# A change to a kernel

A Trainium2 kernel in Tile. Each change is traced through the code before it is run; then its result is given, and at the end why.

## The inputs

From the reference program:

~~~python
D_MODEL = 2048
BATCH = 1
SEQ = 128
DEPTH = 2
DEC_BATCH = 1
DEC_SEQ = 128
PAST_LEN = 128
GRID_W = 64
HEAD_DIM = 128
NA_HEADS = 4
GQA_Q_HEADS = 8
GQA_KV_HEADS = 2
GQA_GROUP = GQA_Q_HEADS // GQA_KV_HEADS
DIFF_HEADS = 4
DIFF_QK_DIM = HEAD_DIM // 2
NA_KH = 8
NA_KW = 16
NA_QC = NA_KW
NA_CB = 2 * NA_KW
Q_BLOCK = 128
D_FF = 4 * D_MODEL
ROPE_THETA = 10000.0
EPS = 1e-6
N_MOD = 6
NEG_BIG = -1e30
NA_W = NA_HEADS * HEAD_DIM
GQA_QW = GQA_Q_HEADS * HEAD_DIM
GQA_KVW = GQA_KV_HEADS * HEAD_DIM
DIFF_W = DIFF_HEADS * HEAD_DIM
D_IN = 3 * NA_W + GQA_QW + 2 * GQA_KVW + 3 * DIFF_W
D_MIX = NA_W + GQA_QW + DIFF_W
IN_SPLITS = (NA_W, 2 * NA_W, 3 * NA_W,
             3 * NA_W + GQA_QW,
             3 * NA_W + GQA_QW + GQA_KVW,
             3 * NA_W + GQA_QW + 2 * GQA_KVW,
             3 * NA_W + GQA_QW + 2 * GQA_KVW + DIFF_W,
             3 * NA_W + GQA_QW + 2 * GQA_KVW + 2 * DIFF_W)
kernel_name = "hybrid_diffusion_prefix_trunk_step"
~~~

The reference program's inputs, by name, type and shape:

~~~text
x_prompt: float32 [1, 128, 2048]
x_sample: float32 [1, 128, 2048]
c: float32 [1, 2048]
cache_na_k: float32 [1, 2, 128, 4, 128]
cache_na_v: float32 [1, 2, 128, 4, 128]
cache_gqa_k: float32 [1, 2, 128, 2, 128]
cache_gqa_v: float32 [1, 2, 128, 2, 128]
cache_diff_k: float32 [1, 2, 128, 4, 128]
cache_diff_v: float32 [1, 2, 128, 4, 128]
c_ctx: float32 [2048]
w_ada: float32 [2, 2048, 12288]
b_ada: float32 [2, 12288]
norm_g: float32 [2, 4, 2048]
w_in: float32 [2, 2048, 4608]
w_out: float32 [2, 2048, 2048]
na_rpb: float32 [2, 4, 15, 31]
gqa_q_g: float32 [2, 128]
gqa_k_g: float32 [2, 128]
diff_lam: float32 [2, 4, 64]
diff_g: float32 [2, 128]
w_up: float32 [2, 2048, 8192]
w_down: float32 [2, 8192, 2048]
~~~

## The kernel

This version passes the check below. Parts that the changes do not touch are left out, as marked.

~~~python
import math
from contextlib import ExitStack
import numpy as np
import concourse.bass as bass
import concourse.tile as tile
from concourse import mybir
from concourse._compat import with_exitstack
F32 = mybir.dt.float32
F32R = mybir.dt.float32r
FP8 = mybir.dt.float8e5
AF = mybir.ActivationFunctionType
ALU = mybir.AluOpType
AX = mybir.AxisListType
PSUM = bass.MemoryType.PSUM
DRAM = bass.MemoryType.DRAM
L = 2
D = 2048
P = 128
KT = D // P
EPS = 1e-6
NEG = -1e30
NRAW = 5
NW = 3
NTMP = 3
NB = 4
NACC = 4
TAIL = 4
OPERANDS = ("big", "XT0", "XT1", "XT2", "XT3", "stg", "tmp")
G_A, G_M = [(2, b) for b in range(4)], [(5, b) for b in range(4)]
M_A = [(i, f) for f in range(4) for i in range(2)]
M_M = [(3 + i, f) for f in range(4) for i in range(2)]
DV_BLOCKS = [G_M, M_A + M_M[:4] + G_A[:3] + G_M]
PE_BLOCKS = [M_A[2:] + G_A + M_M, M_M[4:] + G_A[3:]]
C_ID, C_GC, C_GS, C_DC, C_DS, C_MK, C_END = 0, 128, 256, 384, 448, 512, 576
# ... lines 35 to 38 left out
    for half, co, so in ((32, C_GC, C_GS), (16, C_DC, C_DS)):
# ... lines 40 to 53 left out
@with_exitstack
def trunk(ctx: ExitStack, tc: tile.TileContext, I, O):
    nc = tc.nc
    pe, act, dve, pool = nc.tensor, nc.scalar, nc.vector, nc.gpsimd
    lead = ctx.enter_context(tc.tile_pool(name="lead", bufs=1))
    wp = ctx.enter_context(tc.tile_pool(name="wp", bufs=1))
    op = ctx.enter_context(tc.tile_pool(name="op", bufs=1))
    const = ctx.enter_context(tc.tile_pool(name="const", bufs=1))
    sp = ctx.enter_context(tc.tile_pool(name="sp", bufs=1))
    ps = ctx.enter_context(tc.tile_pool(name="ps", bufs=1, space=PSUM))
    dp = ctx.enter_context(tc.tile_pool(name="dp", bufs=1, space=DRAM))
    def sb(shape, tag, bufs=1, dt=F32):
        pl = op if tag in OPERANDS else sp
        return pl.tile(shape, dt, tag=tag, bufs=bufs, name=tag)
    def psm():
        return ps.tile([P, 512], F32, tag="m", bufs=7 - NACC, name="m")
    cs = const.tile([P, C_END], F32, name="cs")
# ... lines 71 to 73 left out
    sT = const.tile([P, KT, 34], F32, name="sT")
    baT = const.tile([P, L, 96], F32, name="baT")
    ngT = lead.tile([P, L, 4, KT], F32, name="ngT")
    hf = const.tile([P, 8], F32, name="hf")
    mods = [[(lead if 4 * l + i < 3 else const).tile([P, KT, 2], F32, name=f"mod{l}_{i}") for i in range(4)]
            for l in range(L)]
    biasB = const.tile([P, 4, P], F32, name="biasB")
    bcs = const.tile([P, 3, P], F32, name="bcs")
    lam = const.tile([P, 1], F32, name="lam")
    ssA = [const.tile([P, 2, 4], F32, name=f"ssA{i}") for i in range(2)]
    st1 = const.tile([P, 16], F32, name="st1")
    def rstd(out, ss, n, width):
        dve.tensor_scalar(out, ss, 1.0 / n, EPS, ALU.mult, ALU.add)
        pool.tensor_tensor(out, out, hf[:, 0:width], ALU.pow)
    def behind(inst, first):
        if first is not None:
            tc.add_manual_dep(inst.ins, first.ins.name,
                              mybir.DependencyInfo(mybir.DependencyClass.NoSync, mybir.DependencyReason.DATA),
                              reason="issue order")
    mark = {"pt": None, "res": None, "xt": None}
    def tr(out, in_):
        pe.transpose(out, in_, ident)
    def startup():
        for s in range(2):
            x[s] = sb([P, D], "big", 5)
            nc.sync.dma_start(x[s], xd[s])
        cT = sb([P, 2, KT], "cT")
        nc.scalar.dma_start(cT, I["cT"])
        nc.scalar.dma_start(cs, I["consts"])
        nc.scalar.dma_start(baT, I["baT"])
        nc.scalar.dma_start(ngT, I["ngT"])
        dve.memset(sT, 0.0)
        dve.memset(hf, -0.5)
        for v in range(2):
            act.activation(sT[:, :, 2 + v], cT[:, v, :], AF.Silu)
    ada_live = {}
    def ada_mm(l, blks, t, kq, raw, half=None):
        w = 512 if half is None else 256
        if (t, kq) == (0, 0):
            ada_live["ps"] = ps.tile([P, 512], F32, tag="ada", bufs=1, name="ada")
        pa = ada_live["ps"]
        end = t == len(blks) - 1 and kq == 3
        for g in range(4):
            pe.matmul(pa[32 * g:32 * g + 32, 0:w], sT[:, 4 * kq + g, 2 - 2 * t:34 - 2 * t], raw[:, g * w:(g + 1) * w],
                      start=((t, kq) == (0, 0)), stop=end, tile_position=(0, 32 * g))
        if end:
            pt = sb([P, 512], "pt")
            mark["pt"] = act.activation(pt[:, 0:w], pa[:, 0:w], AF.Copy)
            fast.append(ada_post(l, blks, pt, 0 if half is None else 2 * half, w // P))
    gates = [const.tile([P, 2, KT], F32, name=f"gate{w}") for w in range(2)]
    made = set()
    gate_d = {}
    def ada_post(l, blks, pt, j0, nj):
        yield
        m = psm()
        for j in range(nj):
            tr(m[:, j * P:(j + 1) * P], pt[:, j * P:(j + 1) * P])
        yield
        nv = 2 * len(blks)
        red = st1[:, 0:nv * nj].rearrange("p (j v) -> p j v", v=nv)
        dve.tensor_reduce(red, m[:, 0:nj * P].rearrange("p (j g c) -> p j c g", g=4, c=32)[:, :, 0:nv, :], AX.X,
                          ALU.add)
        for t, (sec, blk) in enumerate(blks):
            r = red[:, :, 2 * t:2 * t + 2]
            if sec in (2, 5):
                gate_fin(l, sec, blk, r)
            else:
                mod_fin(l, sec, blk, r, j0, nj)
    def mod_fin(l, sec, blk, red, j0=0, nj=4):
        w = 0 if sec < 3 else 1
        is_sc = sec in (1, 4)
        dst = mods[l][2 * w + (0 if is_sc else 1)]
        k0, k1 = 4 * blk + j0, 4 * blk + j0 + nj
# ... lines 147 to 154 left out
    sB = [const.tile([P, D], F32, name=f"sB{v}") for v in range(2)]
    sB_d = dp.tile([2, D], F32, name="silu")
    dv_live = {}
    def load_sb():
        for v in range(2):
            nc.sync.dma_start(sB[v], I["crow"][v:v + 1, :].to_broadcast([P, D]))
        for v in range(2):
            act.activation(sB[v], sB[v], AF.Silu)
            nc.sync.dma_start(sB_d[v:v + 1, :], sB[v][0:1, :])
    def reload_sb():
        for v in range(2):
            nc.sync.dma_start(sB[v], sB_d[v:v + 1, :].to_broadcast([P, D]))
# ... lines 167 to 185 left out
        k0 = 4 * blk
# ... lines 187 to 193 left out
    def gate_rows(l, w):
# ... lines 195 to 200 left out
        gate_d[l, w] = dp.tile([2, D], F32, tag="gd", bufs=2, name="gd")
        nc.sync.dma_start(gate_d[l, w].rearrange("v (k p) -> (v k) p", p=P), t)
    def load_gates(l, w, rows, c):
        for v in range(2):
            nc.sync.dma_start(rows[v][:, c], gate_d[l, w][v:v + 1, c].to_broadcast([P, c.stop - c.start]))
    XT = [None] * 4
    xr = [None, None]
    nt = [None]
    def new_xt():
        for f in range(4):
            XT[f] = sb([P, 4, 2, 256], f"XT{f}", dt=F32R)
    def make_xt(l, w, f, j0=0, j1=4):
        scl, sh = mods[l][2 * w], mods[l][2 * w + 1]
        c, cn = slice(512 * f + P * j0, 512 * f + P * j1), slice(P * j0, P * j1)
        for s in range(2):
            r = xr[s][:, s:s + 1]
            xn, t = nt[0][:, 2 * s], nt[0][:, 2 * s + 1]
            if s == 0:
                dve.tensor_scalar(xn[:, cn], x[s][:, c], r, None, ALU.mult)
            else:
                act.activation(xn[:, cn], x[s][:, c], AF.Copy, scale=r)
            m = psm()
            for j in range(j0, j1):
                tr(m[:, j * P:(j + 1) * P], xn[:, j * P:(j + 1) * P])
            step = 2 if f == 0 else 4
            for j in range(j0, j1):
                k = 4 * f + j
                jc = slice(j * P, (j + 1) * P)
                if s == 0:
                    dve.tensor_scalar(t[:, jc], m[:, jc], scl[:, k, s:s + 1], sh[:, k, s:s + 1], ALU.mult, ALU.add)
                else:
                    act.activation(t[:, jc], m[:, jc], AF.Identity, bias=sh[:, k, s:s + 1], scale=scl[:, k, s:s + 1])
                if (j + 1) % step == 0:
                    i = j + 1 - step
                    tv = t[:, i * P:(j + 1) * P].rearrange("p (j q) -> p j q", j=step)
                    hi = XT[f][:, i:j + 1, 0, s * P:(s + 1) * P]
                    act.activation(hi, tv, AF.Copy)
                    lo = dve.tensor_tensor(XT[f][:, i:j + 1, 1, s * P:(s + 1) * P], tv, hi.bitcast(F32), ALU.subtract)
        mark["xt"] = lo
    def pre_norm_first():
        nt[0] = sb([P, 4, 512], "big", 5)
        for s in range(2):
            r = st2()
            ss2 = st2()
            for n in range(4):
                j = sb([P, 512], "tmp", NTMP)
                act.activation(j, x[s][:, 512 * n:512 * n + 512], AF.Square, accum_out=ss2[:, n:n + 1])
            dve.tensor_reduce(r[:, s:s + 1], ss2[:, 0:4], AX.X, ALU.add)
            rstd(r[:, s:s + 1], r[:, s:s + 1], D, 1)
            xr[s] = r
    def st2():
        return sb([P, 8], "st2", 8)
    def store_x():
        for s in range(2):
            xd[s] = dp.tile([P, D], F32, tag="xd", bufs=4, name="xd")
            nc.sync.dma_start(xd[s], x[s])
    def load_x():
        for s in range(2):
            x[s] = sb([P, D], "stg", 4)
            nc.sync.dma_start(x[s], xd[s])
    def residual(rows, ss, last, s):
        if not last and s == 0:
            nt[0] = sb([P, 4, 512], "big", 5)
        r = st2()
        dve.tensor_reduce(r[:, 0:1], ss[:, s, :], AX.X, ALU.add)
        rstd(r[:, 0:1], r[:, 0:1], D, 1)
        ss2 = st2()
        for n in range(4):
            c = slice(n * 512, (n + 1) * 512)
            u = dve.scalar_tensor_tensor(x[s][:, c], rows[s][:, c], r[:, 0:1], x[s][:, c], ALU.mult, ALU.add)
            if last:
                nc.sync.dma_start(O["yp" if s == 0 else "ys"][:, c], x[s][:, c])
            else:
                q = act.activation(rows[s][:, c], x[s][:, c], AF.Square, accum_out=ss2[:, n:n + 1])
                if s == 1 and n == 2:
                    behind(q, mark["pt"])
        if s == 0:
            mark["res"] = u
        if not last:
            xr[s] = st2()
            dve.tensor_reduce(xr[s][:, s:s + 1], ss2[:, 0:4], AX.X, ALU.add)
            rstd(xr[s][:, s:s + 1], xr[s][:, s:s + 1], D, 1)
    class Group:
        def __init__(self, ntile, nk, lhs, done, seg=None):
            self.n, self.nk, self.lhs, self.done = ntile, nk, lhs, done
            self.segs = [0, nk] if seg is None else seg
            self.acc = None
            self.q = self.cnt = 0
        def run(self, steps):
            if self.acc is None:
                self.acc = [[ps.tile([P, 512], F32, tag="acc", bufs=NACC, name="acc") for _ in range(self.n)]
                            for _ in range(2)]
            q, i0 = self.q, self.cnt - self.segs[self.q]
            seg = self.segs[q + 1] - self.segs[q]
            end = i0 + len(steps) == seg
            for s in range(2):
                for n in range(self.n):
                    a = self.acc[s][n]
                    for i, (kt, wh, wl) in enumerate(steps):
                        first, last = i0 + i == 0, i0 + i == seg - 1
                        c = slice(n * 512, (n + 1) * 512)
                        xh, xl = self.lhs(kt, s, 0), self.lhs(kt, s, 1)
                        pe.matmul(a, xh, wh[:, c], start=first, stop=False)
                        pe.matmul(a, xh, wl[:, c], start=False, stop=False)
                        pe.matmul(a, xl, wh[:, c], start=False, stop=last)
                    if end:
                        self.done(s, n, a, q)
            self.cnt += len(steps)
            if end:
                self.acc = None
                self.q += 1
        def left(self):
            return self.segs[self.q + 1] - self.cnt
    def lhs_of(tiles, base=0):
        def f(kt, s, p):
            k = kt - base
            return tiles[k // 4][:, k % 4, p, s * P:(s + 1) * P]
        return f
# ... lines 319 to 334 left out
    def head_norm(v, heads, g):
# ... lines 336 to 344 left out
        for s in range(2):
            for h in range(heads):
                c = slice(h * P, (h + 1) * P)
                i = s * heads + h
                dve.scalar_tensor_tensor(v[:, s, c], v[:, s, c], r[:, i:i + 1], g, ALU.mult, ALU.mult)
    def transposed(dst, src, n, scale=None):
        m = psm()
        for j in range(n):
# ... lines 353 to 355 left out
        act.activation(dst, mv, AF.Copy, scale=1.0 if scale is None else scale)
    def load_cache(nm, l, w):
        t = sb([P, 512], "ck" if nm.endswith("k") else "cv")
        nc.sync.dma_start(t[:, 0:w], I[nm][l])
        return t
    def split_out(sub, s, m):
        mv = m.rearrange("p (j q) -> p j q", j=4)
        hi = sub[:, :, 0, s * P:(s + 1) * P]
        act.activation(hi, mv, AF.Copy)
        dve.tensor_tensor(sub[:, :, 1, s * P:(s + 1) * P], mv, hi.bitcast(F32), ALU.subtract)
    def softmax_unit(s, qT, kT, vs, sub, bias):
        nch = 1 + s
        keys = P * nch
        wk = sb([P, 2, 4, 256], "big", 5)
# ... lines 370 to 500 left out
            wk = sb([P, 2, 4, 256], "big", 5)
# ... lines 502 to 569 left out
    def layer_consts(l):
        li = 0.8 - 0.6 * math.exp(-0.3 * l)
        for i, nm in enumerate(("qg", "kg", "dg")):
            nc.sync.dma_start(bcs[:, i, :], I[nm][l:l + 1, :].to_broadcast([P, P]))
        dve.tensor_scalar(bcs[:, 2, :], bcs[:, 2, :], 1.0 - li, None, ALU.mult)
        lf = sb([P, 512], "cv")
        nc.sync.dma_start(lf[:, 0:256], I["lam"][l:l + 1, :].to_broadcast([P, 256]))
        lv = lf[:, 0:256].rearrange("p (a b d) -> p a b d", a=2, b=2)
        pv = lf[:, 256:384].rearrange("p (a d) -> p a d", a=2)
        dve.tensor_tensor(pv, lv[:, :, 0, :], lv[:, :, 1, :], ALU.mult)
        r = st2()
        dve.tensor_reduce(r[:, 0:2], pv, AX.X, ALU.add)
        act.activation(r[:, 0:2], r[:, 0:2], AF.Exp)
        dve.tensor_tensor(lam, r[:, 0:1], r[:, 1:2], ALU.subtract)
        dve.tensor_scalar(lam, lam, li, None, ALU.add)
        rz = lf[0:12, 384:511]
        dve.memset(rz, 0.0)
        nc.sync.dma_start(rz[:, 48:79], I["rpb"][l])
        sc = dp.tile([12, 64, 127], F32, tag="rpbz", bufs=1, name="rpbz")
        nc.sync.dma_start(sc, rz.unsqueeze(1).to_broadcast([12, 64, 127]))
        for rq in range(2):
            for rk in range(2):
                row = rk - rq + 1
                b0 = sc[row:row + 1, 0, 63:127]
                src = bass.AP(tensor=b0.tensor, offset=b0.offset, ap=[[126, 64], [3 * 64 * 127, 4], [1, 64]])
                nc.sync.dma_start(biasB[rq * 64:(rq + 1) * 64, :, rk * 64:(rk + 1) * 64], src)
        bv = biasB.rearrange("p h (r c) -> p (h r) c", r=2)
        dve.tensor_tensor(bv, bv, cs[:, C_MK:C_MK + 64].unsqueeze(1).to_broadcast([P, 8, 64]), ALU.add)
    items = []
    fast, slow, dvq, pend = [], [], [], []
    def flush_up():
        while pend:
            f, *a = pend.pop(0)
            f(*a)
    def step_list(lst, n):
        for _ in range(n):
            if not lst:
                return
            try:
                next(lst[0])
            except StopIteration:
                lst.pop(0)
    def drain(g):
        while g in slow or g in fast:
            step_list(fast, 1)
            step_list(slow, 1)
    def call(fn):
        items.append(("call", fn))
    def ada_items(l, blocks):
        o = len(blocks) % 2
        sets = [blocks[:o]] * o + [blocks[i:i + 2] for i in range(o, len(blocks), 2)]
        return [("ada", I["w_ada"][_pe_no(l, b), kq], (l, bs, t, kq))
                for bs in sets for t, b in enumerate(bs) for kq in range(4)]
    def dv_items(l, blocks):
        return [("dv", I["w_adaT"][_dv_no(l, b), j], (l, *b, j)) for b in blocks for j in range(4)]
    def ahead(ada):
        held = []
        def load():
            for i, it in enumerate(ada):
                t = sb([P, 2048], f"XT{i}")
                nc.sync.dma_start(t, it[1])
                held.append(t)
        def use():
            for t, it in zip(held, ada):
                ada_mm(*it[2], t)
                step_list(fast, 1)
        return load, use
    def weave(trunk_items, fill, dv=(), tail=0):
        nt = sum(1 for i in trunk_items if i[0] == "t")
        nf = (len(fill) - tail) // 2 * 2
        t = used = done = 0
        for it in trunk_items:
            items.append(it)
            if it[0] == "t":
                t += 1
                while used < nf and (used + 1) * nt < t * nf:
                    items.extend(fill[used:used + 2])
                    used += 2
                while done < len(dv) and done * nt < t * len(dv):
                    items.append(dv[done])
                    done += 1
        items.extend(fill[used:])
        items.extend(dv[done:])
    def tchunks(src, base, n, grp, kts_of, pre=None):
        out = []
        for c in range(n):
            kts = kts_of(c)
            h = len(kts) // 2
            out.append(("t", src[base + c], grp, (kts[:h], kts[h:]), pre if pre is None else pre(kts)))
        return out
    for l in range(L):
        S = {}
        def stg_done(key, ntile, after=None, S=S, nseg=5 if l == 0 else 1):
            def f(s, n, a, q):
                if key not in S:
                    S[key] = sb([P, 2, ntile, 512], "stg", 4)
                o = S[key][:, s, n, :]
                if q == 0:
                    act.activation(o, a, AF.Copy)
                else:
                    dve.tensor_tensor(o, o, a, ALU.add)
                if s == 1 and n == ntile - 1 and q == nseg - 1 and after is not None:
                    after()
            return f
        def begin(S=S):
            S["oT"] = [sb([P, 4, 2, 256], "big", 5, F32R) for _ in range(4)]
        def start_gqa(S=S, l=l):
            S["g_gqa"] = gqa(l, S["34"], S["56"], S["oT"])
            slow.append(S["g_gqa"])
        def start_diff(S=S, l=l):
            S["g_diff"] = diff(l, S["56"], S["78"], S["oT"])
            slow.append(S["g_diff"])
        def start_na(S=S, l=l):
            S["g_na"] = na(l, S["01"], S["2"], S["oT"])
            slow.append(S["g_na"])
        xl = lhs_of(XT)
        k2 = lambda c: [2 * c, 2 * c + 1]
        k4 = lambda c: [4 * c + i for i in range(4)]
        wi = I["w_in"][l]
        call(new_xt)
        call(begin)
        after = {"34": None, "56": start_gqa, "78": start_diff, "01": None}
        gr = [Group(2, KT, xl, stg_done(key, 2, after[key]), [0, 2, 4, 8, 12, 16] if l == 0 else None) for key in after]
        cG = [tchunks(wi, 8 * i, 8, g, k2) for i, g in enumerate(gr)]
        g2 = Group(1, KT, xl, stg_done("2", 1, start_na, nseg=1))
        c2 = tchunks(wi, 32, 4, g2, k4)
        if l == 0:
            items.insert(0, ("call", startup))
# ... lines 698 to 711 left out
            for f in range(1, 4):
# ... lines 713 to 720 left out
                else:
                    weave(ch, fill[:8])
            weave(c2, fill[8:16])
            rest, fill = [], fill[16:]
        else:
            for f in range(4):
                call(lambda f=f: make_xt(1, 0, f))
            cG[0].insert(3, ("call", store_x))
            cG[0].insert(1, ("call", reload_sb))
            rest = [c for cg in cG for c in cg] + c2
            fill = ada_items(1, M_M[5:])
            dv = dv_items(1, G_A[:3])
        def o_lhs(S=S):
            return lambda kt, s, p: S["oT"][kt // 4][:, kt % 4, p, s * P:(s + 1) * P]
        def need(kts, S=S):
            g = "g_na" if kts[0] < 4 else ("g_gqa" if kts[0] < 12 else "g_diff")
            return lambda: drain(S[g])
        def wout_gates(nh, S=S, l=l):
            def f():
                drain_fast()
                if "rows" not in S:
                    S["rows"] = [sb([P, D], "stg", 4) for _ in range(2)]
                load_gates(l, 0, S["rows"], slice(1024 * nh, 1024 * nh + 1024))
            return f
        def wout_done(nh, S=S, l=l):
            def f(s, n, a, _):
                nt = 2 * nh + n
                c = slice(nt * 512, (nt + 1) * 512)
                j = sb([P, 512], "tmp", NTMP)
                act.activation(j, a, AF.Square, accum_out=ssA[0][:, s, nt:nt + 1])
                dve.tensor_tensor(S["rows"][s][:, c], S["rows"][s][:, c], a, ALU.mult)
                if (nt, s) == (1, 1):
                    load_x()
                if (nt, s) == (3, 0):
                    residual(S["rows"], ssA[0], False, 0)
            return f
        ko = lambda c: [(2 * c + 4) % KT, (2 * c + 5) % KT]
        pre, fill = fill[-4:], fill[:-4]
        load, use = ahead(pre)
        for nh in range(2):
            rest += tchunks(I["w_out"][l], 8 * nh, 8, Group(2, KT, o_lhs(), wout_done(nh)), ko, need)
            rest.insert(-3, ("call", wout_gates(nh)))
            if nh == 0:
                rest.append(("call", load))
        cut = 0 if l == 0 else 40
        nf = (len(fill) - TAIL) * cut // len(rest) // 2 * 2
        if cut:
            weave(rest[:cut], fill[:nf], dv)
        weave(rest[cut:], fill[nf:], tail=TAIL)
        def after_attn(S=S, l=l, use=use):
            mark["tail"] = mark["pt"]
            use()
            drain_dv()
            drain_fast()
            new_xt()
            mark["pt"] = mark["tail"]
            residual(S["rows"], ssA[0], False, 1)
        call(after_attn)
        for f in range(4):
            call(lambda f=f, l=l: make_xt(l, 1, f))
        M = {"a": [None] * 16}
        def up_evict(A, t, s):
            m = psm()
            for j in range(4):
                tr(m[:, j * P:(j + 1) * P], t[:, j * P:(j + 1) * P])
            u = sb([P, 512], "tmp", NTMP)
            act.activation(u, m, AF.Square)
            hi = A[:, :, 0, s * P:(s + 1) * P]
            uv = u.rearrange("p (j q) -> p j q", j=4)
            act.activation(hi, uv, AF.Copy)
            dve.tensor_tensor(A[:, :, 1, s * P:(s + 1) * P], uv, hi.bitcast(F32), ALU.subtract)
        def up_done(g, M=M):
            def f(s, n, a, _):
                if s == 0:
                    M["a"][2 * g + n] = sb([P, 4, 2, 256], "big", 5, F32R)
                t = sb([P, 512], "qT", 2)
                act.activation(t, a, AF.Relu)
                flush_up()
                pend.append((up_evict, M["a"][2 * g + n], t, s))
            return f
        def down_done(q, nh, M=M, l=l):
            def f(s, n, a, _):
                if "rows" not in M:
                    M["rows"] = [sb([P, D], "stg", 4) for _ in range(2)]
                nt = 2 * nh + n
                c = slice(nt * 512, (nt + 1) * 512)
                rw = M["rows"][s]
                if q == 0:
                    act.activation(rw[:, c], a, AF.Copy)
                else:
                    dve.tensor_tensor(rw[:, c], rw[:, c], a, ALU.add)
                if q == 3:
                    drain_fast()
                    j = sb([P, 512], "tmp", NTMP)
                    act.activation(j, rw[:, c], AF.Square, accum_out=ssA[1][:, s, nt:nt + 1])
                    dve.tensor_tensor(rw[:, c], rw[:, c], sB[s][:, c], ALU.mult)
                    if (nt, s) == (3, 0):
                        residual(M["rows"], ssA[1], l == L - 1, 0)
            return f
        if l + 1 < L:
            last = ada_items(1, G_A[3:] + M_M[4:5])
            load, use = ahead(last[4:])
        rest = []
        for q in range(4):
            for g in range(2 * q, 2 * q + 2):
                rest += tchunks(I["w_up"][l], 8 * g, 8, Group(2, KT, xl, up_done(g)), k2)
            for nh in range(2):
                al = lambda kt, s, p, M=M, q=q: M["a"][4 * q + kt // 4][:, kt % 4, p, s * P:(s + 1) * P]
                rest += tchunks(I["w_down"][l], 16 * q + 8 * nh, 8, Group(2, KT, al, down_done(q, nh)), k2)
            if q == 3 and l + 1 < L:
                rest.insert(-8, ("call", load))
        if l + 1 < L:
            rest.insert(1, ("call", load_sb))
            g, m = dv_items(0, G_M), dv_items(1, M_A + M_M[:4])
            dv = [x for i in range(16) for x in m[3 * i:3 * i + 3] + g[i:i + 1]]
            weave(rest[:4], [])
            weave(rest[4:115], [], dv)
            call(lambda: (drain_dv(), drain_fast()))
            items.append(rest[115])
            call(lambda l=l: load_gates(l, 1, sB, slice(0, D)))
            call(lambda l=l: layer_consts(l + 1))
            items.extend(rest[116:])
            items.extend(last[:4])
        else:
            weave(rest[:2], [])
            weave(rest[2:100], [], dv_items(1, G_M))
            call(lambda: (drain_dv(), drain_fast()))
            items.append(rest[100])
            call(lambda l=l: load_gates(l, 1, sB, slice(0, D)))
            items.extend(rest[101:])
        def after_mlp(M=M, l=l, use=use):
            if l + 1 < L:
                mark["tail"] = mark["pt"]
                use()
                mark["pt"] = mark["tail"]
            drain_fast()
            residual(M["rows"], ssA[1], l == L - 1, 1)
        call(after_mlp)
    def drain_dv():
        while dvq:
            step_list(dvq, 1)
    def drain_fast():
        while fast:
            step_list(fast, 1)
    chunks = [it for it in items if it[0] != "call"]
    raws = {}
    state = {"dma": 0, "live": 0, "split": 0, "credit": 0.0}
    subs = [(i, j) for i, it in enumerate(chunks) if it[0] == "t" for j in range(2)]
    sub_no = {}
    for k, v in enumerate(subs):
        sub_no[v] = k
    splits = {}
    def issue():
        while state["dma"] < len(chunks) and state["live"] < NRAW:
            i = state["dma"]
            r = wp.tile([P, 2048], F32, tag="raw", bufs=NRAW, name="raw")
            nc.sync.dma_start(r[:, 0:chunks[i][1].shape[1]], chunks[i][1])
            raws[i] = r
            state["dma"] += 1
            state["live"] += 1
    def split_to(k):
        while state["split"] <= min(k, len(subs) - 1):
            i, j = subs[state["split"]]
            if i not in raws:
                return
            r = raws[i][:, j * 1024:(j + 1) * 1024]
            wh = wp.tile([P, 1024], F32R, tag="wh", bufs=NW, name="wh")
            wl = wp.tile([P, 1024], F32R, tag="wl", bufs=NW, name="wl")
            act.activation(wh, r, AF.Copy)
            behind(dve.tensor_tensor(wl, r, wh.bitcast(F32), ALU.subtract), mark["res"])
            splits[(i, j)] = (wh, wl)
            state["split"] += 1
            if j == 1:
                del raws[i]
                state["live"] -= 1
                issue()
    ci = 0
    for it in items:
        if it[0] == "call":
            it[1]()
            continue
        issue()
# ... lines 903 to 909 left out
            def release():
                state["live"] -= 1
                issue()
# ... lines 913 to 915 left out
        else:
            if it[4] is not None:
                it[4]()
            g, ksub = it[2], it[3]
            w = 512 * g.n
            whole = g.left() == 2 * len(ksub[0])
            steps = []
            for j in range(2):
                split_to(sub_no[(ci, j)] + NW - 1)
                wh, wl = splits.pop((ci, j))
                steps += [(kt, wh[:, i * w:(i + 1) * w], wl[:, i * w:(i + 1) * w]) for i, kt in enumerate(ksub[j])]
                if not whole:
                    g.run(steps)
                    steps = []
                elif j == 1:
                    g.run(steps)
                flush_up()
                step_list(fast, 1)
                step_list(slow, 2)
                state["credit"] += 0.5 + 0.5 * (len(dvq) > 1)
                if state["credit"] >= 1.0:
                    step_list(dvq, 1)
                    state["credit"] -= 1.0
        ci += 1
    drain_fast()
def _pe_no(l, b):
    return PE_BLOCKS[l].index(b) + l * len(PE_BLOCKS[0])
def _dv_no(l, b):
    return DV_BLOCKS[l].index(b) + l * len(DV_BLOCKS[0])
def _f(a):
    return np.ascontiguousarray(a)
def _layout(v):
# ... lines 948 to 958 left out
    for a, b in (("c_na_k", "cache_na_k"), ("c_na_v", "cache_na_v"), ("c_gqa_k", "cache_gqa_k"),
                 ("c_gqa_v", "cache_gqa_v"), ("c_diff_k", "cache_diff_k"), ("c_diff_v", "cache_diff_v")):
        g[a] = _f(v[b].reshape(L, P, -1))
    def tiles(w, kt):
        l, k, n = w.shape
        return w.reshape(l, k // (P * kt), kt, P, n).transpose(0, 1, 3, 2, 4).reshape(l, k // (P * kt), P, kt * n)
# ... lines 965 to 975 left out
    g["w_out"] = _f(np.concatenate([tiles(wo[:, :, o:o + 1024], 2) for o in (0, 1024)], 1))
    g["w_up"] = _f(np.concatenate([tiles(v["w_up"][:, :, o:o + 1024], 2) for o in range(0, 8192, 1024)], 1))
    g["w_down"] = _f(np.concatenate(
        [tiles(v["w_down"][:, k:k + 2048, o:o + 1024], 2) for k in range(0, 8192, 2048) for o in (0, 1024)], 1))
    return g
_OUTS = {"yp": (P, D), "ys": (P, D), "nk": (L, P, 512), "nv": (L, P, 512), "gk": (L, P, 256), "gv": (L, P, 256),
         "dk": (L, P, 512), "dv": (L, P, 512)}
def build(tc, I, O):
    trunk(tc, I, O)
def kernel(**inputs):
# ... lines 986 to 989 left out
    I = {k[:-3]: nc.dram_tensor(k, a.shape, mybir.dt.from_np(a.dtype), kind="ExternalInput").ap()
         for k, a in arrays.items()}
    O = {k: nc.dram_tensor(k + "_out", s, F32, kind="ExternalOutput").ap() for k, s in _OUTS.items()}
# ... lines 993 to 999 left out
~~~

## The check

Each version is built for the chip and then run in the instruction-level simulator with its race detector on. The run must end, and the outputs must be finite and agree with the reference within bounds. A version can fail by a data race, a semaphore race, a deadlock, NaN or inf, wrong values, a read of memory that it has not written, or a refusal by the build. The simulator fills memory that was never written with NaN and refuses most reads of bytes that still belong to an earlier tile. Tile gives a tile its slot at its first write; tiles of one tag take their slots in the order in which the code first writes them, while other ready work may be reordered; a deadlock over slots is found when the kernel is built.

## Change 1, to the kernel above

~~~diff
--- before.py
+++ after.py
@@ -54,7 +54,21 @@
 @with_exitstack
 def trunk(ctx: ExitStack, tc: tile.TileContext, I, O):
     nc = tc.nc
-    pe, act, dve, pool = nc.tensor, nc.scalar, nc.vector, nc.gpsimd
+    mark = {"xt": None, "keep": False}
+    class Engine:
+        def __init__(self, e):
+            self.e = e
+        def __getattr__(self, name):
+            f = getattr(self.e, name)
+            def g(*a, **k):
+                i = f(*a, **k)
+                if mark["keep"]:
+                    tc.keep_in_program_order(i)
+                return i
+            return g
+    pe, act, dve, pool = Engine(nc.tensor), Engine(nc.scalar), Engine(nc.vector), Engine(nc.gpsimd)
+    def keep(on):
+        mark["keep"] = on
     lead = ctx.enter_context(tc.tile_pool(name="lead", bufs=1))
     wp = ctx.enter_context(tc.tile_pool(name="wp", bufs=1))
     op = ctx.enter_context(tc.tile_pool(name="op", bufs=1))
@@ -90,7 +104,6 @@
             tc.add_manual_dep(inst.ins, first.ins.name,
                               mybir.DependencyInfo(mybir.DependencyClass.NoSync, mybir.DependencyReason.DATA),
                               reason="issue order")
-    mark = {"pt": None, "res": None, "xt": None}
     def tr(out, in_):
         pe.transpose(out, in_, ident)
     def startup():
@@ -109,17 +122,25 @@
     ada_live = {}
     def ada_mm(l, blks, t, kq, raw, half=None):
         w = 512 if half is None else 256
-        if (t, kq) == (0, 0):
+        no = ada_live.get("no", 0)
+        if no == 0:
             ada_live["ps"] = ps.tile([P, 512], F32, tag="ada", bufs=1, name="ada")
         pa = ada_live["ps"]
-        end = t == len(blks) - 1 and kq == 3
+        end = no == 4 * len(blks) - 1
+        ada_live["no"] = 0 if end else no + 1
         for g in range(4):
             pe.matmul(pa[32 * g:32 * g + 32, 0:w], sT[:, 4 * kq + g, 2 - 2 * t:34 - 2 * t], raw[:, g * w:(g + 1) * w],
-                      start=((t, kq) == (0, 0)), stop=end, tile_position=(0, 32 * g))
+                      start=(no == 0), stop=end, tile_position=(0, 32 * g))
         if end:
+            ada_live["end"] = (l, blks, 0 if half is None else 2 * half, w)
+            if not mark["keep"]:
+                ada_end()
+    def ada_end():
+        if "end" in ada_live:
+            l, blks, j0, w = ada_live.pop("end")
             pt = sb([P, 512], "pt")
-            mark["pt"] = act.activation(pt[:, 0:w], pa[:, 0:w], AF.Copy)
-            fast.append(ada_post(l, blks, pt, 0 if half is None else 2 * half, w // P))
+            act.activation(pt[:, 0:w], ada_live["ps"][:, 0:w], AF.Copy)
+            fast.append(ada_post(l, blks, pt, j0, w // P))
     gates = [const.tile([P, 2, KT], F32, name=f"gate{w}") for w in range(2)]
     made = set()
     gate_d = {}
@@ -206,37 +227,42 @@
     XT = [None] * 4
     xr = [None, None]
     nt = [None]
-    def new_xt():
-        for f in range(4):
+    def new_xt(fs=range(4)):
+        for f in fs:
             XT[f] = sb([P, 4, 2, 256], f"XT{f}", dt=F32R)
+    def xt_turn(f, s, j0, j1):
+        c, cn = slice(512 * f + P * j0, 512 * f + P * j1), slice(P * j0, P * j1)
+        r = xr[s][:, s:s + 1]
+        xn = nt[0][:, 2 * s]
+        if s == 0:
+            dve.tensor_scalar(xn[:, cn], x[s][:, c], r, None, ALU.mult)
+        else:
+            act.activation(xn[:, cn], x[s][:, c], AF.Copy, scale=r)
+        m = psm()
+        for j in range(j0, j1):
+            tr(m[:, j * P:(j + 1) * P], xn[:, j * P:(j + 1) * P])
+        return m
+    def xt_fin(l, w, f, s, m, j0, j1):
+        scl, sh = mods[l][2 * w], mods[l][2 * w + 1]
+        t = nt[0][:, 2 * s + 1]
+        step = 2 if f == 0 else 4
+        for j in range(j0, j1):
+            k = 4 * f + j
+            jc = slice(j * P, (j + 1) * P)
+            if s == 0:
+                dve.tensor_scalar(t[:, jc], m[:, jc], scl[:, k, s:s + 1], sh[:, k, s:s + 1], ALU.mult, ALU.add)
+            else:
+                act.activation(t[:, jc], m[:, jc], AF.Identity, bias=sh[:, k, s:s + 1], scale=scl[:, k, s:s + 1])
+            if (j + 1) % step == 0:
+                i = j + 1 - step
+                tv = t[:, i * P:(j + 1) * P].rearrange("p (j q) -> p j q", j=step)
+                hi = XT[f][:, i:j + 1, 0, s * P:(s + 1) * P]
+                act.activation(hi, tv, AF.Copy)
+                mark["xt"] = dve.tensor_tensor(XT[f][:, i:j + 1, 1, s * P:(s + 1) * P], tv, hi.bitcast(F32),
+                                               ALU.subtract)
     def make_xt(l, w, f, j0=0, j1=4):
-        scl, sh = mods[l][2 * w], mods[l][2 * w + 1]
-        c, cn = slice(512 * f + P * j0, 512 * f + P * j1), slice(P * j0, P * j1)
         for s in range(2):
-            r = xr[s][:, s:s + 1]
-            xn, t = nt[0][:, 2 * s], nt[0][:, 2 * s + 1]
-            if s == 0:
-                dve.tensor_scalar(xn[:, cn], x[s][:, c], r, None, ALU.mult)
-            else:
-                act.activation(xn[:, cn], x[s][:, c], AF.Copy, scale=r)
-            m = psm()
-            for j in range(j0, j1):
-                tr(m[:, j * P:(j + 1) * P], xn[:, j * P:(j + 1) * P])
-            step = 2 if f == 0 else 4
-            for j in range(j0, j1):
-                k = 4 * f + j
-                jc = slice(j * P, (j + 1) * P)
-                if s == 0:
-                    dve.tensor_scalar(t[:, jc], m[:, jc], scl[:, k, s:s + 1], sh[:, k, s:s + 1], ALU.mult, ALU.add)
-                else:
-                    act.activation(t[:, jc], m[:, jc], AF.Identity, bias=sh[:, k, s:s + 1], scale=scl[:, k, s:s + 1])
-                if (j + 1) % step == 0:
-                    i = j + 1 - step
-                    tv = t[:, i * P:(j + 1) * P].rearrange("p (j q) -> p j q", j=step)
-                    hi = XT[f][:, i:j + 1, 0, s * P:(s + 1) * P]
-                    act.activation(hi, tv, AF.Copy)
-                    lo = dve.tensor_tensor(XT[f][:, i:j + 1, 1, s * P:(s + 1) * P], tv, hi.bitcast(F32), ALU.subtract)
-        mark["xt"] = lo
+            xt_fin(l, w, f, s, xt_turn(f, s, j0, j1), j0, j1)
     def pre_norm_first():
         nt[0] = sb([P, 4, 512], "big", 5)
         for s in range(2):
@@ -258,54 +284,108 @@
         for s in range(2):
             x[s] = sb([P, D], "stg", 4)
             nc.sync.dma_start(x[s], xd[s])
-    def residual(rows, ss, last, s):
-        if not last and s == 0:
-            nt[0] = sb([P, 4, 512], "big", 5)
+    def res_scale(ss, s):
         r = st2()
         dve.tensor_reduce(r[:, 0:1], ss[:, s, :], AX.X, ALU.add)
         rstd(r[:, 0:1], r[:, 0:1], D, 1)
+        return r
+    def res_add(rows, r, s, last):
         ss2 = st2()
         for n in range(4):
             c = slice(n * 512, (n + 1) * 512)
-            u = dve.scalar_tensor_tensor(x[s][:, c], rows[s][:, c], r[:, 0:1], x[s][:, c], ALU.mult, ALU.add)
+            dve.scalar_tensor_tensor(x[s][:, c], rows[s][:, c], r[:, 0:1], x[s][:, c], ALU.mult, ALU.add)
             if last:
                 nc.sync.dma_start(O["yp" if s == 0 else "ys"][:, c], x[s][:, c])
             else:
-                q = act.activation(rows[s][:, c], x[s][:, c], AF.Square, accum_out=ss2[:, n:n + 1])
-                if s == 1 and n == 2:
-                    behind(q, mark["pt"])
-        if s == 0:
-            mark["res"] = u
-        if not last:
-            xr[s] = st2()
-            dve.tensor_reduce(xr[s][:, s:s + 1], ss2[:, 0:4], AX.X, ALU.add)
-            rstd(xr[s][:, s:s + 1], xr[s][:, s:s + 1], D, 1)
+                act.activation(rows[s][:, c], x[s][:, c], AF.Square, accum_out=ss2[:, n:n + 1])
+        return ss2
+    def res_norm(s, ss2):
+        xr[s] = st2()
+        dve.tensor_reduce(xr[s][:, s:s + 1], ss2[:, 0:4], AX.X, ALU.add)
+        rstd(xr[s][:, s:s + 1], xr[s][:, s:s + 1], D, 1)
+    edge = {}
+    def edge_done(rows, ss, s, n, last, mul):
+        if (n, s) == (3, 0):
+            mul()
+            edge["r0"] = res_scale(ss, 0)
+        elif (n, s) == (2, 1):
+            edge["ss2"] = res_add(rows, edge["r0"], 0, last)
+            mul()
+        elif (n, s) == (3, 1):
+            if not last:
+                nt[0] = sb([P, 4, 512], "big", 5)
+                res_norm(0, edge["ss2"])
+            mul()
+            edge["r1"] = res_scale(ss, 1)
+            edge["rows"] = rows
+        else:
+            mul()
+    def edge_turn():
+        new_xt([0])
+        edge["m"] = xt_turn(0, 0, 0, 2)
+    def edge_head(l, w):
+        def f(s, j, part):
+            if (s, j) == (0, 0):
+                part(0, True, True)
+                part(1, True, False)
+                xt_fin(l, w, 0, 0, edge["m"], 0, 2)
+                ss2 = res_add(edge["rows"], edge["r1"], 1, False)
+                part(1, False, True)
+                res_norm(1, ss2)
+            elif (s, j) == (1, 0):
+                xt_fin(l, w, 0, 1, xt_turn(0, 1, 0, 2), 0, 2)
+                edge["m"] = xt_turn(0, 0, 2, 4)
+            elif (s, j) == (1, 1):
+                xt_fin(l, w, 0, 0, edge["m"], 2, 4)
+                xt_fin(l, w, 0, 1, xt_turn(0, 1, 2, 4), 2, 4)
+                part(2, True, True)
+        return f
+    def edge_items(l, w, tail, held, first):
+        use = lambda a, b: call(lambda: held(a, b))
+        use(0, 1)
+        items.extend(tail[:3])
+        call(edge_turn)
+        items.extend(tail[3:])
+        use(1, 4)
+        call(lambda: new_xt([1, 2, 3]))
+        first[2].head = edge_head(l, w)
+        items.append(first)
+        call(ada_end)
+        call(lambda: make_xt(l, w, 1))
+        call(lambda: keep(False))
     class Group:
         def __init__(self, ntile, nk, lhs, done, seg=None):
             self.n, self.nk, self.lhs, self.done = ntile, nk, lhs, done
             self.segs = [0, nk] if seg is None else seg
-            self.acc = None
+            self.acc = self.head = None
             self.q = self.cnt = 0
-        def run(self, steps):
+            self.final = False
+        def run(self, steps, hook=None):
             if self.acc is None:
                 self.acc = [[ps.tile([P, 512], F32, tag="acc", bufs=NACC, name="acc") for _ in range(self.n)]
                             for _ in range(2)]
             q, i0 = self.q, self.cnt - self.segs[self.q]
             seg = self.segs[q + 1] - self.segs[q]
-            end = i0 + len(steps) == seg
+            num = sum(len(st) for st in steps)
+            end = i0 + num == seg
             for s in range(2):
-                for n in range(self.n):
-                    a = self.acc[s][n]
-                    for i, (kt, wh, wl) in enumerate(steps):
-                        first, last = i0 + i == 0, i0 + i == seg - 1
-                        c = slice(n * 512, (n + 1) * 512)
-                        xh, xl = self.lhs(kt, s, 0), self.lhs(kt, s, 1)
-                        pe.matmul(a, xh, wh[:, c], start=first, stop=False)
-                        pe.matmul(a, xh, wl[:, c], start=False, stop=False)
-                        pe.matmul(a, xl, wh[:, c], start=False, stop=last)
-                    if end:
-                        self.done(s, n, a, q)
-            self.cnt += len(steps)
+                i1 = i0
+                for j, st in enumerate(steps):
+                    if hook is not None:
+                        st = hook(s, j)
+                    for n in range(self.n):
+                        a = self.acc[s][n]
+                        for i, (kt, wh, wl) in enumerate(st):
+                            first, last = i1 + i == 0, i1 + i == seg - 1
+                            c = slice(n * 512, (n + 1) * 512)
+                            xh, xl = self.lhs(kt, s, 0), self.lhs(kt, s, 1)
+                            pe.matmul(a, xh, wh[:, c], start=first, stop=False)
+                            pe.matmul(a, xh, wl[:, c], start=False, stop=False)
+                            pe.matmul(a, xl, wh[:, c], start=False, stop=last)
+                        if end and j == len(steps) - 1:
+                            self.done(s, n, a, q)
+                    i1 += len(st)
+            self.cnt += num
             if end:
                 self.acc = None
                 self.q += 1
@@ -629,10 +709,9 @@
                 t = sb([P, 2048], f"XT{i}")
                 nc.sync.dma_start(t, it[1])
                 held.append(t)
-        def use():
-            for t, it in zip(held, ada):
+        def use(a, b):
+            for t, it in list(zip(held, ada))[a:b]:
                 ada_mm(*it[2], t)
-                step_list(fast, 1)
         return load, use
     def weave(trunk_items, fill, dv=(), tail=0):
         nt = sum(1 for i in trunk_items if i[0] == "t")
@@ -686,8 +765,9 @@
         k2 = lambda c: [2 * c, 2 * c + 1]
         k4 = lambda c: [4 * c + i for i in range(4)]
         wi = I["w_in"][l]
-        call(new_xt)
-        call(begin)
+        if l == 0:
+            call(new_xt)
+            call(begin)
         after = {"34": None, "56": start_gqa, "78": start_diff, "01": None}
         gr = [Group(2, KT, xl, stg_done(key, 2, after[key]), [0, 2, 4, 8, 12, 16] if l == 0 else None) for key in after]
         cG = [tchunks(wi, 8 * i, 8, g, k2) for i, g in enumerate(gr)]
@@ -723,10 +803,11 @@
             weave(c2, fill[8:16])
             rest, fill = [], fill[16:]
         else:
-            for f in range(4):
-                call(lambda f=f: make_xt(1, 0, f))
-            cG[0].insert(3, ("call", store_x))
-            cG[0].insert(1, ("call", reload_sb))
+            edge_items(l, 0, *end_mlp, cG[0].pop(0))
+            call(begin)
+            cG[0].insert(2, ("call", store_x))
+            cG[0].insert(1, ("call", lambda: make_xt(1, 0, 3)))
+            cG[0].insert(0, ("call", lambda: (make_xt(1, 0, 2), reload_sb())))
             rest = [c for cg in cG for c in cg] + c2
             fill = ada_items(1, M_M[5:])
             dv = dv_items(1, G_A[:3])
@@ -748,17 +829,18 @@
                 c = slice(nt * 512, (nt + 1) * 512)
                 j = sb([P, 512], "tmp", NTMP)
                 act.activation(j, a, AF.Square, accum_out=ssA[0][:, s, nt:nt + 1])
-                dve.tensor_tensor(S["rows"][s][:, c], S["rows"][s][:, c], a, ALU.mult)
+                mul = lambda: dve.tensor_tensor(S["rows"][s][:, c], S["rows"][s][:, c], a, ALU.mult)
+                edge_done(S["rows"], ssA[0], s, nt, False, mul)
                 if (nt, s) == (1, 1):
                     load_x()
-                if (nt, s) == (3, 0):
-                    residual(S["rows"], ssA[0], False, 0)
             return f
         ko = lambda c: [(2 * c + 4) % KT, (2 * c + 5) % KT]
         pre, fill = fill[-4:], fill[:-4]
         load, use = ahead(pre)
         for nh in range(2):
-            rest += tchunks(I["w_out"][l], 8 * nh, 8, Group(2, KT, o_lhs(), wout_done(nh)), ko, need)
+            go = Group(2, KT, o_lhs(), wout_done(nh))
+            go.final = nh == 1
+            rest += tchunks(I["w_out"][l], 8 * nh, 8, go, ko, need)
             rest.insert(-3, ("call", wout_gates(nh)))
             if nh == 0:
                 rest.append(("call", load))
@@ -766,18 +848,10 @@
         nf = (len(fill) - TAIL) * cut // len(rest) // 2 * 2
         if cut:
             weave(rest[:cut], fill[:nf], dv)
-        weave(rest[cut:], fill[nf:], tail=TAIL)
-        def after_attn(S=S, l=l, use=use):
-            mark["tail"] = mark["pt"]
-            use()
-            drain_dv()
-            drain_fast()
-            new_xt()
-            mark["pt"] = mark["tail"]
-            residual(S["rows"], ssA[0], False, 1)
-        call(after_attn)
-        for f in range(4):
-            call(lambda f=f, l=l: make_xt(l, 1, f))
+        weave(rest[cut:-1], fill[nf:-TAIL])
+        call(lambda: (drain_dv(), drain_fast()))
+        items.append(rest[-1])
+        end_attn = fill[-TAIL:], use
         M = {"a": [None] * 16}
         def up_evict(A, t, s):
             m = psm()
@@ -813,9 +887,8 @@
                     drain_fast()
                     j = sb([P, 512], "tmp", NTMP)
                     act.activation(j, rw[:, c], AF.Square, accum_out=ssA[1][:, s, nt:nt + 1])
-                    dve.tensor_tensor(rw[:, c], rw[:, c], sB[s][:, c], ALU.mult)
-                    if (nt, s) == (3, 0):
-                        residual(M["rows"], ssA[1], l == L - 1, 0)
+                    mul = lambda: dve.tensor_tensor(rw[:, c], rw[:, c], sB[s][:, c], ALU.mult)
+                    edge_done(M["rows"], ssA[1], s, nt, l == L - 1, mul)
             return f
         if l + 1 < L:
             last = ada_items(1, G_A[3:] + M_M[4:5])
@@ -826,36 +899,35 @@
                 rest += tchunks(I["w_up"][l], 8 * g, 8, Group(2, KT, xl, up_done(g)), k2)
             for nh in range(2):
                 al = lambda kt, s, p, M=M, q=q: M["a"][4 * q + kt // 4][:, kt % 4, p, s * P:(s + 1) * P]
-                rest += tchunks(I["w_down"][l], 16 * q + 8 * nh, 8, Group(2, KT, al, down_done(q, nh)), k2)
+                gd = Group(2, KT, al, down_done(q, nh))
+                gd.final = (q, nh) == (3, 1)
+                rest += tchunks(I["w_down"][l], 16 * q + 8 * nh, 8, gd, k2)
             if q == 3 and l + 1 < L:
                 rest.insert(-8, ("call", load))
+        first = rest.pop(0)
+        edge_items(l, 1, *end_attn, first)
+        rest.insert(0, ("call", lambda l=l: make_xt(l, 1, 2)))
+        rest.insert(2, ("call", lambda l=l: make_xt(l, 1, 3)))
         if l + 1 < L:
             rest.insert(1, ("call", load_sb))
             g, m = dv_items(0, G_M), dv_items(1, M_A + M_M[:4])
             dv = [x for i in range(16) for x in m[3 * i:3 * i + 3] + g[i:i + 1]]
-            weave(rest[:4], [])
-            weave(rest[4:115], [], dv)
+            weave(rest[:6], [])
+            weave(rest[6:117], [], dv)
             call(lambda: (drain_dv(), drain_fast()))
-            items.append(rest[115])
+            items.append(rest[117])
             call(lambda l=l: load_gates(l, 1, sB, slice(0, D)))
             call(lambda l=l: layer_consts(l + 1))
-            items.extend(rest[116:])
-            items.extend(last[:4])
+            items.extend(rest[118:])
+            end_mlp = last[:4], use
         else:
-            weave(rest[:2], [])
-            weave(rest[2:100], [], dv_items(1, G_M))
+            weave(rest[:4], [])
+            weave(rest[4:102], [], dv_items(1, G_M))
             call(lambda: (drain_dv(), drain_fast()))
-            items.append(rest[100])
+            items.append(rest[102])
             call(lambda l=l: load_gates(l, 1, sB, slice(0, D)))
-            items.extend(rest[101:])
-        def after_mlp(M=M, l=l, use=use):
-            if l + 1 < L:
-                mark["tail"] = mark["pt"]
-                use()
-                mark["pt"] = mark["tail"]
-            drain_fast()
-            residual(M["rows"], ssA[1], l == L - 1, 1)
-        call(after_mlp)
+            items.extend(rest[103:])
+            call(lambda M=M: (res_add(M["rows"], edge["r1"], 1, True), keep(False)))
     def drain_dv():
         while dvq:
             step_list(dvq, 1)
@@ -878,22 +950,29 @@
             raws[i] = r
             state["dma"] += 1
             state["live"] += 1
-    def split_to(k):
-        while state["split"] <= min(k, len(subs) - 1):
-            i, j = subs[state["split"]]
-            if i not in raws:
-                return
-            r = raws[i][:, j * 1024:(j + 1) * 1024]
+    def split_part(k, hi, lo):
+        i, j = subs[k]
+        if i not in raws:
+            return False
+        r = raws[i][:, j * 1024:(j + 1) * 1024]
+        if hi:
             wh = wp.tile([P, 1024], F32R, tag="wh", bufs=NW, name="wh")
             wl = wp.tile([P, 1024], F32R, tag="wl", bufs=NW, name="wl")
             act.activation(wh, r, AF.Copy)
-            behind(dve.tensor_tensor(wl, r, wh.bitcast(F32), ALU.subtract), mark["res"])
             splits[(i, j)] = (wh, wl)
+        if lo:
+            wh, wl = splits[(i, j)]
+            dve.tensor_tensor(wl, r, wh.bitcast(F32), ALU.subtract)
             state["split"] += 1
             if j == 1:
                 del raws[i]
                 state["live"] -= 1
                 issue()
+        return True
+    def split_to(k):
+        while state["split"] <= min(k, len(subs) - 1):
+            if not split_part(state["split"], True, True):
+                return
     ci = 0
     for it in items:
         if it[0] == "call":
@@ -920,15 +999,35 @@
             w = 512 * g.n
             whole = g.left() == 2 * len(ksub[0])
             steps = []
+            pairs = lambda j, t: [(kt, t[0][:, i * w:(i + 1) * w], t[1][:, i * w:(i + 1) * w])
+                                  for i, kt in enumerate(ksub[j])]
+            k0 = sub_no[(ci, 0)]
+            if whole and g.final:
+                split_to(k0 + 1)
+                keep(True)
+            if g.head is not None:
+                got = {}
+                def hook(s, j, g=g, hk=g.head):
+                    hk(s, j, lambda k, hi, lo: split_part(k0 + k, hi, lo))
+                    if j not in got:
+                        got[j] = pairs(j, splits.pop((ci, j)))
+                    return got[j]
+                g.head = None
+                g.run(ksub, hook)
+                ci += 1
+                continue
             for j in range(2):
-                split_to(sub_no[(ci, j)] + NW - 1)
+                if not (whole and g.final):
+                    split_to(k0 + j + NW - 1)
                 wh, wl = splits.pop((ci, j))
-                steps += [(kt, wh[:, i * w:(i + 1) * w], wl[:, i * w:(i + 1) * w]) for i, kt in enumerate(ksub[j])]
+                steps += pairs(j, (wh, wl))
                 if not whole:
-                    g.run(steps)
+                    g.run([steps])
                     steps = []
                 elif j == 1:
-                    g.run(steps)
+                    g.run([steps])
+                    if g.final:
+                        break
                 flush_up()
                 step_list(fast, 1)
                 step_list(slow, 2)
~~~

### Trace

1. Hunks in the diff's order.
- Engine wrapper: every engine call passes through `g`, and `tc.keep_in_program_order(i)` is called while `mark["keep"]` is set. `mark` moves up.
- `ada_mm`: counts calls in `ada_live["no"]`. The PSUM "ada" evacuation moves to `ada_end`, deferred while keep is on. Tag "pt".
- `new_xt(fs)`, `xt_turn`, `xt_fin`, `make_xt`: the old body is cut in two. Tags XT0..3, "m", "big"; operands `mods`, `xr`.
- `residual` becomes `res_scale`, `res_add`, `res_norm`, plus `edge_done`, `edge_turn`, `edge_head`, `edge_items`.
- `Group.run`: takes a list of step lists and a hook. Tag "acc".
- `use(a, b)`: no longer steps `fast`.
- Layer bodies: `after_attn` and `after_mlp` removed with their `drain_fast()`; the `make_xt` calls for f = 2, 3 go between chunks; weave indices shift.
- `split_part`, and the chunk loop with `g.final` and `g.head`. Tags "wh", "wl", "raw".

2. Wrapper. `behind` uses `inst.ins`, and the wrapper returns `i` unchanged. `nc.sync` and `nc.scalar.dma_start` stay unwrapped. What `keep_in_program_order` does is the builder's matter; nothing rests on it here.

3. `ada_mm` counting. The last set of a tail has two blocks, so eight calls. New order: `use(0, 1)` gives (t=1, kq=0) at no=0, three tail items give (0,0..2), the fourth gives (0,3), and `use(1, 4)` gives (1,1..3), with no=7 as end. Does reordering spoil accumulation? `start=(no == 0)` is set on the four matmuls of the first call, one per 32-partition quadrant. The Trainium skill's page on PSUM states that `first_mm` clears the bits of the whole bank on the quadrants written, so each of the four opens its own quadrant and later calls add. A sum over (t, kq) in any order is the same sum; t selects columns of `sT`. Closed by `start=(no == 0), stop=end`.

4. Is the "ada" bank free at `use(0, 1)`? Earlier sets end with keep off, so `ada_end()` runs at once and emits the copy out. `weave(rest[cut:-1], fill[nf:-TAIL])` finishes whole sets before keep goes on. Closed.

5. PSUM "m" has 7-4 = 3 slots. Edge: `edge_turn` holds one; in the hook at (0,0) `xt_fin` reads it; at (1,0) `xt_turn(0, 1, 0, 2)` takes a second and finishes it, then `edge["m"]` a third; at (1,1) that is read before the last turn. Never more than two live. Closed.

6. "acc" has four slots. The head's `run` makes four tiles, first written after `hook(0, 0)`. The old four are read by `wout_done` or `down_done`, whose last product `mul()` at (3,1) is emitted before the edge. Closed.

7. "wh"/"wl", NW = 3. At a final whole chunk `split_to(k0 + 1)` leaves only that chunk's two halves split. The hook's `part(0, True, True)` takes the third slot; `part(1, True, False)` takes the slot of the first final half, whose readers are the final chunk's matmuls, emitted earlier. `part(2, True, True)` comes at (1,1), when `splits` already holds parts 0 and 1, so it takes the slot of the final chunk's second half. Next item: `split_to(k0 + 0 + 2)` asks for parts 2 to 4 of the old numbering in order, as `state["split"]` has advanced three. Part 3 reuses part 0's slot, whose last reader was in the head's run. Closed.

8. Residual pieces. `edge_done` order: n runs inside s, so the callbacks of the second half come as (2,0), (3,0), (2,1), (3,1). `r0` is made at (3,0), used at (2,1); `ss2` made there, read at (3,1); `r1` made at (3,1), used in the hook at (0,0). `edge_turn` at s = 0 reads `xr[0]` from `res_norm(0, ...)` and `nt[0]`, both set at (3,1). For the last layer `res_add(..., "r1", 1, True)` follows. Closed.

9. Who writes `mods` before `make_xt` reads it? `xt_fin` reads `scl[:, k, s:s + 1]` with k = 4f+j. For layer 1, w = 1, f = 3 this is k = 12..15 of `mods[1][2]` and `mods[1][3]`. Their source is blocks (4,3) and (3,3). `M_M` lists (3,0),(4,0),(3,1),(4,1),(3,2),(4,2),(3,3),(4,3). The dv items cover `M_M[:4]`, the `last` items `M_M[4:5]`, and `fill = ada_items(1, M_M[5:])` the remaining three. `ada_items` groups these as [(4,2)] and [(3,3),(4,3)]. The second set's eight items are exactly tail plus `pre`, so both blocks finish in the edge itself.

10. When does that set reach `mod_fin`? `call(ada_end)` after the head chunk appends `ada_post` to `fast`. The generator reads `yield`, then `m = psm()` and transposes, `yield`, then the reduce and `mod_fin`. It needs three `next` calls. `fast` was emptied before the final chunk by `drain_dv(), drain_fast()`, so this generator is first in line.

11. Count the steps before f = 3 in layer 1. `rest.pop(0)` removes t0; `insert(0, make_xt 2)` and `insert(2, make_xt 3)` give [X2, t1, X3, t2, ...]. `weave(rest[:4], [])` adds nothing between. The head item ends in `continue` without stepping `fast`; `make_xt(l, w, 1)`, `keep(False)` and X2 do not step it. t1 runs `step_list(fast, 1)` for j = 0 and j = 1: two steps. After them the transposes are emitted and the generator stands at its second `yield`. X3 is traced next; the third step comes only in t2.

12. Does anything else step it? t1 is not the end of its group, so no `done` runs; `flush_up` has nothing to do with `fast`; `slow` items are attention generators already drained by `need`. The old code had `drain_fast()` in `after_attn` before any `make_xt`; that line went with the block. So `make_xt(1, 1, 3)` precedes the writes of k = 12..15 in program order, and Tile makes the later write wait for the read (a WAR dependency), not the reverse.

13. What is read? `mods` tiles are allocated once from bufs=1 pools, so these bytes belong to the tile itself and were never written. They hold the NaN fill. `dve.tensor_scalar(t, m, scl, sh, mult, add)` and the `Identity` activation then yield NaN in `XT[3]`, which the up matmuls read. Part of each tile is already written (k = 0..11), so this is no wholly unwritten tile.

14. Layer 0 has the same item order with `load_sb` between X2 and t1: [X2, load_sb, t1, X3, ...], two steps again. Its `fill` is built in left-out lines, so its last blocks are not certain, though `PE_BLOCKS[0]` ends in `M_M`. The mlp-to-attention edge is sound: its f = 3 needs `M_A`, which comes from `dv_items` drained earlier.

15. Weighing: steps 3 to 8 close. Steps 9 to 13 give a certain fault on every schedule, since program order fixes which value the read gets. Race detection does not fire, because the pair is ordered. The forecast is that NaN appears in the modulated activations of block 3, at layer 1 at the latest; the root is a read of unwritten bytes, and it shows itself as NaN.

Verdict before the run: it produces NaN or inf (chance of passing: 6 in 100).

### Result

The version read memory that it had not written, or went out of bounds.

~~~text
RuntimeError: Attempt to read data for sbuf tensor mod0_2_82 (id: 13) accessed memory that's uninitialized
~~~

## Trying a fix

Steps 10 to 14 found this fault. `mod0_2` in the message is `mods[0][2]`, layer 0's scale for w = 1, so step 14's layer-0 case shows itself first, likely on k = 12..15. The repair must finish the pending `ada_post` before `make_xt(l, 1, 3)`.

~~~diff
--- before.py
+++ after.py
@@ -908,5 +908,5 @@
         edge_items(l, 1, *end_attn, first)
         rest.insert(0, ("call", lambda l=l: make_xt(l, 1, 2)))
-        rest.insert(2, ("call", lambda l=l: make_xt(l, 1, 3)))
+        rest.insert(2, ("call", lambda l=l: (drain_fast(), make_xt(l, 1, 3))))
         if l + 1 < L:
             rest.insert(1, ("call", load_sb))
~~~

`drain_fast()` supplies the third step, so the reduce and `mod_fin` are written before block 3 reads the scale and shift, in both layers. The item count and weave indices stay the same. The waiting "m" tile was already written and is only read, so no slot is added. What remains is a second fault later in the new edge order, or a layer-0 block order in left-out lines that differs from `PE_BLOCKS`; both look unlikely. Chance of passing: 82 in 100.

The patched version passed the check.

The run confirms that running the queued `ada_post` to its end before `make_xt(l, 1, 3)` removes the refused read, and that no second fault shows in this check; the patched version was not run on a chip. It cures the fault and gives up only the wait of that last step for a later chunk. Placing f = 3 after the next chunk should also do, since block 3 is first multiplied at kt 12; that was not run.

## Why change 1 failed

The deciding rule is that a read takes what earlier program order wrote; a write emitted later can only be made to wait for it. It follows from dependencies being tracked in the order in which the code emits instructions. Before the change, `drain_fast()` in `after_attn` stood ahead of each `make_xt(l, 1, f)` and protected these columns. A chip would be harmed (not run): it would scale by whatever those bytes held.

The trace in hindsight. The cause was right, but its visible form was not. Steps 10 to 12 decided it, and recounted, these hold. Step 13, "then yield NaN in `XT[3]`", step 15, "it shows itself as NaN", and the verdict of NaN or inf are false as to the failure: the simulator refused the read as uninitialized before any value was used. Step 7 is false in one detail, "when `splits` already holds parts 0 and 1": the hook popped both into `got` at (0,0) and (0,1), so at (1,1) `splits` holds neither. It also says that the next item asks for "parts 2 to 4": part 2 is already split, so `split_to` splits only parts 3 and 4. Its count of slots stands. Step 4 is too wide in "Earlier sets end with keep off": the set before the edge from layer 0's MLP is that of layer 0's attention edge, which ends with keep on. Its copy out is emitted by `call(ada_end)` after the head chunk, before the next `use(0, 1)`, so the bank is still free there. Step 14 left layer 0 uncertain because of the left-out `fill` lines. The message names a layer-0 tile, and with the patched version passing, it bears out that layer 0 has the same shortfall. One patched line serves both layers.

To carry over. When a drain of a generator queue is removed and its consumer is moved between chunks, count the `next` calls the producer needs against the steps actually emitted before the consumer. A shortfall here is a read of unwritten columns, which this simulator refuses outright.
